# A change to a kernel

A Trainium2 kernel in raw Bass. Each change is traced through the code before it is run; then its result is given, and at the end why.

## The inputs

From the reference program:

~~~python
D_MODEL = 2048
BATCH = 1
SEQ = 256
DEPTH = 1
DEC_BATCH = 8
DEC_SEQ = 8
PAST_LEN = 1024
PAGE_SIZE = 128
HEAD_DIM = 64
ATT_HEADS = (D_MODEL // 2) // HEAD_DIM
ATT_GROUPS = ATT_HEADS // 4
ATT_HPG = ATT_HEADS // ATT_GROUPS
ATT_WIDTH = ATT_HEADS * HEAD_DIM
KV_WIDTH = ATT_GROUPS * HEAD_DIM
N_BRANCH = 3
CMP_BLOCK = 32
CMP_STRIDE = 16
CMP_RATIO = CMP_BLOCK // CMP_STRIDE
CMP_HIDDEN = 256
SEL_BLOCK = 64
N_SEL = 8
WINDOW = 512
Q_BLOCK = 128
HG_KEY = 128
HG_VAL = 128
HG_HEADS = (D_MODEL // 2) // HG_VAL
HG_WIDTH = HG_HEADS * HG_VAL
HG_CHUNK = 64
MIX_WIDTH = ATT_WIDTH + HG_WIDTH
D_FF = 256 * ((8 * D_MODEL // 3 + 255) // 256)
N_BUCKETS = 32
MAX_DISTANCE = 1024
EPS = 1e-6
IN_SPLITS = (ATT_WIDTH, 2 * N_BRANCH * KV_WIDTH, N_BRANCH * ATT_HEADS,
             HG_HEADS * HG_KEY, HG_HEADS * HG_KEY, HG_WIDTH, HG_WIDTH)
D_IN = sum(IN_SPLITS)
kernel_name = 'nsa_hgrn2_macaron_decode_step'
~~~

The reference program's inputs, by name, type and shape:

~~~text
x_prompt: float32 [1, 256, 2048]
x_sample: float32 [8, 8, 2048]
cache_cmp_kv: float32 [1, 80, 128, 2, 4, 64]
cache_slc_kv: float32 [1, 80, 128, 2, 4, 64]
state_win_kv: float32 [1, 8, 512, 2, 4, 64]
state_hgrn: float32 [1, 8, 8, 128, 128]
page_table: int32 [8, 8]
rel_bias_table: float32 [32, 16]
hgrn_lower_bound: float32 [2, 1024]
norm_ffn1: float32 [1, 2048]
w_ffn1_gate_up: float32 [1, 2048, 11264]
w_ffn1_down: float32 [1, 5632, 2048]
norm_mix: float32 [1, 2048]
w_in: float32 [1, 2048, 6704]
q_norm: float32 [1, 4, 4, 64]
k_norm: float32 [1, 3, 4, 64]
w_cmp1: float32 [1, 2, 2, 1024, 256]
b_cmp1: float32 [1, 2, 256]
w_cmp2: float32 [1, 2, 256, 64]
b_cmp2: float32 [1, 2, 64]
attn_out_norm: float32 [1, 1024]
hgrn_out_norm: float32 [1, 8, 128]
w_out: float32 [1, 2048, 2048]
norm_ffn2: float32 [1, 2048]
w_ffn2_gate_up: float32 [1, 2048, 11264]
w_ffn2_down: float32 [1, 5632, 2048]
~~~

## The kernel

This version passes the check below. Parts that the changes do not touch are left out, as marked.

~~~python
from contextlib import ExitStack
import numpy as np
import concourse.bass as bass
from concourse import mybir
F32 = mybir.dt.float32
F32R = mybir.dt.float32r
I32 = mybir.dt.int32
ALU = mybir.AluOpType
ACT = mybir.ActivationFunctionType
AX = mybir.AxisListType
P = 128
D = 2048
KT = D // P
TP, NB, TS = 256, 8, 8
T = TP + NB * TS
DFF = 5632
GROUPS = 2
# ... lines 18 to 20 left out
NPG = PAST // PAGE
HD, HEADS, G = 64, 16, 4
# ... lines 23 to 25 left out
HG = 8
# ... lines 27 to 31 left out
C_CP = C_CS + TS * 64
C_ALL = C_CP + TP * 16
NKS = 1616
# ... lines 35 to 40 stand in the diff
        self.make = make
    def __missing__(self, name):
        self[name] = self.make("s_" + name)
        return self[name]
class Chain:
    def __init__(self, eng, sem):
        self.eng, self.sem, self.base, self.k, self.mark = eng, sem, 0, 0, 0
    def __call__(self, ins):
        ins.then_inc(self.sem, 1)
        self.k += 1
        self.eng.wait_ge(self.sem, self.base + self.k)
# ... lines 52 to 57 left out
def build(nc, io, scr):
    ctx = ExitStack()
    with ctx:
        BASE = 16512
        KB = 1024
        def at(name, off, shape, dt=F32):
            n = 4
            for d in shape[1:]:
                n *= d
            assert off * KB + n <= 207.8 * KB, (name, off, n)
            return nc.alloc_sbuf_tensor_at(name, shape, dt, offset=BASE + -(-int(off * KB) // 32) * 32)
        s = Sems(lambda n: ctx.enter_context(nc.semaphore(n)))
        bank = [ctx.enter_context(nc.psum_tensor(f"bank{i}", [P, 512], F32)) for i in range(8)]
        ident = at("ident", 0, [P, P])
        ones = at("ones", 0.5, [P, P])
        pair_ones = at("pair_ones", 1, [P, P])
        same_gt = at("same_gt", 1.5, [P, P])
        gain1 = at("gain1", 2, [P, KT])
# ... lines 76 to 81 left out
        b1c = at("b1c", 2.3125, [P, 4])
        b2k = at("b2k", 2.34375, [P, 1])
        b2v = at("b2v", 2.375, [64, HD])
        eps_c = at("eps_c", 2.625, [P, 1])
# ... lines 86 to 89 left out
        table = at("table", 3.09375, [33, HEADS])
        ptab = at("ptab", 3.1875, [1, NB * NPG], I32)
# ... lines 92 to 94 left out
        kcs = at("kcs", 4.125, [P, 2, NB * 64])
        vcs = at("vcs", 8.125, [64, NB, G * HD])
        xt = at("xt", 16.125, [P, KT, T])
        xh = at("xh", 36.125, [P, KT, T], F32R)
        xl = at("xl", 56.125, [P, KT, T], F32R)
# ... lines 100 to 105 left out
        sq = at("sq", 195.2, [P, 4, T])
# ... lines 107 to 110 left out
        sqsum = at("sqsum", 202.95, [P, T])
        rt = at("rt", 204.25, [P, T])
        rs = at("rs", 206.5, [P, T])
# ... lines 114 to 120 left out
        xh2 = at("xh2", 140.125, [P, KT, T], F32R)
        xl2 = at("xl2", 160.125, [P, KT, T], F32R)
# ... lines 123 to 142 stand in the diff
        w1p = at("w1p", 90.125, [P, 2, 2, 8, 256])
        chp = at("chp", 122.125, [P, 8, 66])
# ... lines 145 to 187 left out
        am = at("am", 68.125, [P, HG, 64])
        ebl = at("ebl", 67.5, [P, HG, NB])
# ... lines 190 to 196 stand in the diff
        dn = lambda f, g: dict(kind="dn", f=f, g=g, n=2 * KT, body=8, size=HALF * P, m=P)
        phases = [ph(0, g) for g in range(GROUPS) for ph in (gu, dn)]
        phases += [dict(kind="in", t0=0, n=20, body=4, size=D, m=P, col=0),
# ... lines 200 to 204 left out
        for k, ph in enumerate(phases):
# ... lines 206 to 212 left out
        FFN1, MIX_IN, MIX_OUT, FFN2 = phases[:4], phases[4:7], phases[7:8], phases[8:]
        FFN1[-1]["norm"], MIX_OUT[0]["norm"] = 1, 2
        FIRST = dict(h=(hh, hl), sg=sg, ht=ht, tg=tg, tu=tu, rs=rs)
        SECOND = dict(h=(hh2, hl2), sg=sg2, ht=ht2, tg=tg2, tu=tu2, rs=rs2)
# ... lines 217 to 223 stand in the diff
            iters = ph["n"] // ph["body"]
            if ph["norm"]:
                for i in range(iters):
                    do(i, i == iters - 1)
                return
            if iters > 1:
                with eng.Fori(0, iters - 1) as i:
                    do(i, False)
            do(iters - 1, True)
# ... lines 233 to 245 left out
        def load_weights(sp, ph):
            def do(i, last):
                for j in range(ph["body"]):
                    a = ph["n0"] + j
                    sp.wait_ge(s["lo_ready"], a + 1 + ph["body"] * i)
                    dst = wraw[:, a % RAW, 0:ph["size"]].rearrange("p (k m) -> p k m", m=ph["m"])
                    sp.dma_start(dst, w_src(ph, i, j)).then_inc(s[f"raw{a % RAW}"], 16)
            steps(sp, ph, do)
        def split_hi(act, ph, a, i, size):
            act.wait_ge(s[f"raw{a % RAW}"], 16 * (a // RAW + 1) + 16 * (ph["body"] // RAW) * i)
            act.wait_ge(s["tile_done"], a + 1 + ph["body"] * i)
            act.activation(whi[:, a % 2, 0:size], wraw[:, a % RAW, 0:size], ACT.Copy).then_inc(s["hi_ready"], 1)
        def split_lo(dve, ph, a, i, size):
            dve.wait_ge(s["hi_ready"], a + 1 + ph["body"] * i)
            dve.tensor_tensor(wlo[:, a % 2, 0:size], wraw[:, a % RAW, 0:size], whi[:, a % 2, 0:size].bitcast(F32),
                              ALU.subtract).then_inc(s["lo_ready"], 1)
        def size_after(ph, j, last):
            return ph["next"] if last and j == ph["body"] - 1 else ph["size"]
        def act_phase(act, ph):
            def do(i, last):
                for j in range(ph["body"]):
                    a = ph["n0"] + j
                    if size := size_after(ph, j, last):
                        split_hi(act, ph, a + 1, i, size)
                    if ph["kind"] == "gu" and j % 2 == 0:
                        k = ph["pair0"] + j // 2
                        act.wait_ge(s["tg_ready"], k + 1 + 2 * i)
                        act.wait_ge(s["ev"], ph["ev0"] - 1 + j // 2 + 2 * i)
                        act.activation(ph["b"]["sg"][:, k % 2, :], ph["b"]["tg"][:, k % 2, :], ACT.Silu
                                       ).then_inc(s["sg_ready"], 1)
                    if ph["norm"] and (ph["kind"] == "out" or j % 2):
                        q = j if ph["kind"] == "out" else j // 2
# ... lines 278 to 284 stand in the diff
            def do(i, last):
                for j in range(ph["body"]):
# ... lines 287 to 334 left out
        def pe_phase(pe, ph):
            def do(i, last):
                for j in range(ph["body"]):
# ... lines 338 to 348 left out
                    for k in range(kts):
# ... lines 350 to 356 left out
                        mm = pe.matmul(b, wlo[:, a % 2, c], h[:, kk, :], start=False, stop=end)
                    mm.then_inc(s["tile_done"], 1)
            if ph["kind"] == "dn":
                pe.wait_ge(s["ev"], ph["ev0"])
            steps(pe, ph, do)
        def act_split_x(act, k, t):
            hi, lo = NORMS[k]["x"]
            act.activation(hi[:, t, :], xt[:, t, :], ACT.Copy, scale=NORMS[k]["gain"][:, t:t + 1]).then_inc(s["nxh"], 1)
        def dve_split_x(dve, k, t):
            hi, lo = NORMS[k]["x"]
            dve.wait_ge(s["nxh"], KT * k + t + 1)
# ... lines 368 to 410 stand in the diff
        TOK = [(0, P), (P, P), (2 * P, NB * TS)]
        def pe_compress_rows(pe, u, v, src, nch, ready, count):
# ... lines 413 to 427 stand in the diff
                    for j in range(8):
# ... lines 429 to 439 stand in the diff
            else:
                nb, cw = (2, 64) if nch == P else (1, 16)
                for g in range(G):
                    for b in range(nb):
                        o = (g * nb + b) * HD
                        for et in range(2):
                            c0 = g * nch + b * cw
                            mm = pe.matmul(bank[7][0:cw, o:o + HD], hcv[:, et, c0:c0 + cw], w2v[:, 1, et, :],
                                           start=et == 0, stop=et == 1)
                mm.then_inc(s["c_2"], 1)
        def pe_compress_norm(pe, k, nch, kq):
            pe.wait_ge(s["c_sq"], k + 1)
            pe.matmul(bank[6][:, 256:256 + 2 * nch], pair_ones[:, :], kq[1][:, 0:2 * nch], start=True, stop=True
# ... lines 453 to 478 stand in the diff
            for g2 in range(2):
                c = slice(g2 * nch, (g2 + 1) * nch)
                dve.scalar_tensor_tensor(out=dst(g2), in0=kq[0][:, c], scalar=gain_k[:, g2:g2 + 1], in1=kq[3][:, c],
                                         op0=ALU.mult, op1=ALU.mult).then_inc(s["c_kc"], 1)
        def dve_compress_values(dve, u, nch, i):
            dve.wait_ge(s["c_2"], u + 1)
            if nch == P:
                src = bank[7][0:64, :].rearrange("p (g b d) -> p b g d", g=4, b=2)
                for b in range(2):
                    dve.tensor_tensor(vcs[:, bass.ds(2 * i + b, 1), :].rearrange("p o (g d) -> p (o g) d", d=HD),
                                      src[:, b], b2v[:, :].unsqueeze(1).to_broadcast([64, 4, HD]),
                                      ALU.add).then_inc(s["c_vc"], 1)
            else:
# ... lines 492 to 507 stand in the diff
        def act_qk(act):
            act.activation(gsig[:, 0:TP], proj[0:48, T_GATE, 0:TP], ACT.Sigmoid).then_inc(s["g_sig"], 1)
# ... lines 510 to 512 left out
            for x in range(len(QK) + 1):
                if x < len(QK):
                    if x >= 2:
                        act.wait_ge(s["m_ss"], x - 1)
                    act.activation(msq[:, x % 2, :], proj[:, QK[x], :], ACT.Square).then_inc(s["m_sq"], 1)
                if x >= 1:
# ... lines 519 to 521 left out
                    act.activation(mrt[:, (x - 1) % 2, :], bank[(x - 1) % 2][:, 0:T], ACT.Sqrt, scale=1.0 / HD,
                                   bias=eps_c[:, 0:1]).then_inc(s["m_rt"], 1)
# ... lines 524 to 597 left out
        def mix_sync(sp):
# ... lines 599 to 622 left out
            for b in range(NB):
                sp.dma_start(io["o_win_sample"][0, b, 512 - TS:512].rearrange("t v g d -> t (v g d)"),
                             kvt[TS * b:TS * b + TS, 2, 1024:1536]).then_inc(s["kv_out"], 16)
            sp.wait_ge(s["g_sig"], 2)
            sp.dma_start(scr["gates"], gsig[:, TP:T]).then_inc(s["gs_out"], 16)
            sp.wait_ge(s["gs_out"], 16)
# ... lines 629 to 640 stand in the diff
                             ).then_inc(s["tb_ld"], 16)
            for h in range(HEADS):
                r = slice(TS * h, TS * h + TS)
                sp.dma_start(bbr[r, 0:1032], bias_ap(h * C_ALL + 120, [[1, TS], [1, 1032]])).then_inc(s["bb_ld"], 16)
                sp.dma_start(bbr[r, 1032:1552], bias_ap(h * C_ALL + C_WIN, [[1, TS], [1, 520]])).then_inc(s["bb_ld"], 16)
                sp.dma_start(bbr[r, 1552:1616], bias_ap(h * C_ALL + C_CS, [[64, TS], [1, 64]])).then_inc(s["bb_ld"], 16)
            sp.wait_ge(s["a_o"], 16)
            with sp.Fori(0, NB) as b:
                for k in range(NPG):
                    page = sp.value_load(ptab[0:1, bass.ds(NPG * b + k, 1)], min_val=0, max_val=cache_slc.shape[0] - 1)
# ... lines 651 to 655 left out
            sp.wait_ge(s["s_o"], 4 * NB + 1)
# ... lines 657 to 673 left out
        UNITS = [(i, g) for i in range(2) for g in range(G)]
# ... lines 675 to 884 left out
            def do(b, last):
                act.wait_ge(s["s_cm"], b + 1)
                exp(2, 1552, 1616).then_inc(s["s_ce"], 1)
                act.wait_ge(s["s_wm"], b + 1)
                exp(1, 1032, 1552).then_inc(s["s_e"], 1)
                if not last:
                    keys(b + 1)
                act.wait_ge(s["s_sm"], b + 1)
                exp(0, 0, 1032).then_inc(s["s_e"], 1)
                for r in (0, 2):
                    act.wait_ge(s["s_ptr"], 4 * b + r + 1)
                    act.activation(pts[:, r * 512:(r + 1) * 512], bank[r % 2][:, :], ACT.Copy).then_inc(s["s_eva"], 1)
# ... lines 897 to 993 left out
        CH, SUB = 64, 16
        NC = TP // CH
# ... lines 996 to 1353 left out
        def mix_dve(dve):
            link = Chain(dve, s["dve_chain"])
            dve.wait_ge(s["ev"], EV_IN)
# ... lines 1357 to 1364 left out
            dve.sem_inc(s["s_add"], 1)
            dve.sem_inc(s["s_o"], 1)
# ... lines 1367 to 1370 left out
        def mix_pool(pool):
            pool.wait_ge(s["ev"], EV_IN)
            pool.memset(q2[:, :, :, :, :].rearrange("p a b c t -> p (a b c t)"), 0.0).then_inc(s["q2_zero"], 1)
            pool.memset(chp[:, :, 64:66], 0.0).then_inc(s["chp_pad"], 1)
            pool_gates(pool)
# ... lines 1376 to 1432 stand in the diff
            for ph in MIX_OUT + FFN2:
                load_weights(sp, ph)
            mix_sync_end(sp)
# ... lines 1436 to 1441 stand in the diff
                (b2v[:, :], io["b_cmp2"][0, 1].unsqueeze(0).to_broadcast([64, HD])),
                (gain1[:, :], io["norm_ffn1"][0].rearrange("(k p) -> p k", p=P)),
# ... lines 1444 to 1447 left out
                (gain_att[:, :], io["attn_out_norm"][0].rearrange("(k p) -> p k", p=P)),
                (gain_hg[:, :], io["hgrn_out_norm"][0].rearrange("h d -> d h")),
# ... lines 1450 to 1491 stand in the diff
            for ph in MIX_IN:
                act_phase(act, ph)
            mix_act(act)
            split_hi(act, MIX_OUT[0], MIX_OUT[0]["n0"], 0, D)
            for ph in MIX_OUT:
                act_phase(act, ph)
# ... lines 1498 to 1546 stand in the diff
            dve_norm(dve, 1)
# ... lines 1548 to 1553 left out
            dve.wait_ge(s["ev"], FFN2[0]["ev0"])
# ... lines 1555 to 1606 stand in the diff
         ('o_hgrn_sample', (1, NB, HG, P, P))]
def _constants():
# ... lines 1609 to 1619 left out
    seen = np.concatenate([full >= 0, (win >= 0) & (win < 512),
                           np.tile(np.arange(64) < 63, TS), (cp >= 0) & np.tile(np.arange(16) < 15, TP)])
    onehot = np.zeros((33, C_ALL), np.float32)
    onehot[np.where(seen, bucket(dist), 32), np.arange(C_ALL)] = 1.0
# ... lines 1624 to 1630 left out
    cst, bst = 16 * np.arange(64)[:, None], 64 * np.arange(17)[None]
    ov = np.clip(np.minimum(cst + 32, bst + 64) - np.maximum(cst, bst), 0, None) / 32
# ... lines 1633 to 1644 stand in the diff
    for name, shape in _OUTS:
        io[name] = nc.dram_tensor(name, shape, F32, kind="ExternalOutput").ap()
    scr = {"bias": nc.dram_tensor("scratch_bias", (HEADS, C_ALL), F32, kind="Internal").ap(),
# ... lines 1648 to 1651 stand in the diff
~~~

## The check

Each version is built for the chip and then run in the instruction-level simulator with its race detector on. The run must end, and the outputs must be finite and agree with the reference within bounds. A version can fail by a data race, a semaphore race, a deadlock, NaN or inf, wrong values, a read of memory that it has not written, or a refusal by the build. The simulator fills memory that was never written with NaN and refuses most reads of bytes that still belong to an earlier tile. The race detector takes semaphore waits and drains, with what follows from them, as order. Queue order serves between TensorE's matmuls and transposes, except in the row-tile case below; on another engine it does not order a compute instruction's write after an earlier compute instruction's read, whatever the distance. It also counts as data races, when nothing orders them, two engines on one PSUM bank and 32-partition quadrant, reads included; two matmuls from different row tiles of one tiling mode into one bank and quadrant; and two Pool instructions in which different Q7 cores both read or both write the same 16 partitions, the cores being counted from each operand's start partition. A wait on an engine's compute instruction covers its earlier compute instructions. Most reads of SBUF or PSUM bytes last written under another tensor's name are refused, padding included.

## Change 1, to the kernel above

~~~diff
--- before.py
+++ after.py
@@ -35,6 +35,7 @@
 RAW = 4
 SLOTS = 5
 N_SMALL = 21
+NB_ROWS = -(-C_ALL // 512)
 class Sems(dict):
     def __init__(self, make):
         super().__init__()
@@ -123,20 +124,20 @@
         hl2 = at("hl2", 180.125, [P, FG, T], F32R)
         sq2 = at("sq2", 180.125, [P, 4, T])
         sqsum2 = at("sqsum2", 185.25, [P, T])
-        w1 = at("w1", 36.125, [P, 2, 2, 8, 256])
-        rows = at("rows", 68.125, [P, 2, 16, 256])
-        ch = [at(f"ch{v}", 100.125 + 16.25 * v, [P, 8, 520]) for v in range(2)]
-        rows_g = at("rows_g", 140.125, [P, 2, G, 16 * HD])
-        hc = at("hc", 132.75, [P, 2, 512])
-        w2 = at("w2", 136.75, [P, 2, 2, HD])
-        kraw = at("kraw", 189, [P, 256])
-        ksq = at("ksq", 190, [P, 256])
-        krt = at("krt", 191, [P, 256])
-        krs = at("krs", 201.2, [P, 256])
-        kq_s = [kraw, ksq, krt, krs]
-        xin = at("xin", 140.125, [P, 3, D])
+        brow = at("brow", 36.125, [HEADS, C_ALL])
+        w1raw = at("w1raw", 76.125, [P, 8, 2, 256])
+        pages = [at(f"pages{k}", 92.125 + 16 * k, [P, 16, G, 8, 8]) for k in range(2)]
+        sq0 = at("sq0", 124.125, [P, 4, T])
+        sqsum0 = at("sqsum0", 129.25, [P, T])
+        rt0 = at("rt0", 130.5, [P, T])
+        hc = at("hc", 132.125, [P, 2, 512])
+        kq_s = [at(f"kq_s{k}", 136.125 + k, [P, 256]) for k in range(4)]
+        w1h = at("w1h", 140.125, [P, 8, 2, 256], F32R)
+        w1l = at("w1l", 156.125, [P, 8, 2, 256], F32R)
+        chh = at("chh", 172.125, [P, 8, 520], F32R)
+        chl = at("chl", 188.375, [P, 8, 520], F32R)
+        w2 = at("w2", 204.75, [P, 2, 2, HD])
         onehot = at("onehot", 172.125, [33, C_ALL])
-        brow = at("brow", 197.125, [HEADS, 2, 512])
         q2 = at("q2", 36.125, [P, 2, 2, 4, T])
         kvt = at("kvt", 56.125, [P, 3, 12 * P])
         rows_p = at("rows_p", 74.125, [16, G, 16 * HD])
@@ -190,7 +191,6 @@
         ebc = at("ebc", 67.75, [P, 4, HG])
         vm_ = at("vm", 116.125, [64, 2, NB, P])
         s0 = at("s0", 36.125, [P, SLOTS, NB, P])
-        so = at("so", 76.125, [P, 3, D])
         block = ctx.enter_context(nc.Block())
         X = lambda a: a.rearrange("p a b -> p (a b)")
         gu = lambda f, g: dict(kind="gu", f=f, g=g, n=2 * FG, body=4, size=D, m=P)
@@ -217,7 +217,7 @@
         for ph in phases:
             ph["b"] = SECOND if ph.get("f") else FIRST
             ph["x"] = (xh2, xl2) if ph.get("f") else (xh, xl)
-        NORMS = [dict(x=(xh, xl), sq=sq, sum=sqsum, rt=rt, rs=rs, gain=gain1),
+        NORMS = [dict(x=(xh, xl), sq=sq0, sum=sqsum0, rt=rt0, rs=rs, gain=gain1),
                  dict(x=(xh, xl), sq=sq, sum=sqsum, rt=rt, rs=rs, gain=gain_mix),
                  dict(x=(xh2, xl2), sq=sq2, sum=sqsum2, rt=rt2, rs=rs2, gain=gain2)]
         def steps(eng, ph, do):
@@ -278,7 +278,7 @@
                         m = 4 * i + q
                         act.wait_ge(s["ev"], ph["ev0"] + m + 1)
                         act_split_x(act, ph["norm"], m)
-                        act.wait_ge(s["nsum"], KT * (ph["norm"] - 1) + m + 1)
+                        act.wait_ge(s["nsum"], KT * ph["norm"] + m + 1)
                         act.activation(NORMS[ph["norm"]]["sq"][:, q, :], xt[:, m, :], ACT.Square).then_inc(s["nsq"], 1)
             steps(act, ph, do)
         def dve_phase(dve, ph):
@@ -368,43 +368,25 @@
             dve.scalar_tensor_tensor(out=lo[:, t, :], in0=xt[:, t, :], scalar=NORMS[k]["gain"][:, t:t + 1],
                                      in1=hi[:, t, :].bitcast(F32), op0=ALU.mult, op1=ALU.subtract).then_inc(s["nxl"], 1)
         def act_norm(act, k):
-            if k == 0:
-                for t in range(KT):
-                    act_split_x(act, 0, t)
-                    if t >= 4:
-                        act.wait_ge(s["nss"], t - 3)
-                    act.activation(sq[:, t % 4, :], xt[:, t, :], ACT.Square).then_inc(s["nsq"], 1)
-            act.wait_ge(s["nss"], KT + k)
-            act.activation(NORMS[k]["rt"][:, :], bank[4][:, 0:T], ACT.Sqrt, scale=1.0 / D, bias=eps_c[:, 0:1]
+            act.wait_ge(s["nss"], k + 1)
+            act.activation(NORMS[k]["rt"][:, :], bank[7][:, 0:T], ACT.Sqrt, scale=1.0 / D, bias=eps_c[:, 0:1]
                            ).then_inc(s["nrt"], 1)
         def pe_norm(pe, k):
-            if k == 0:
-                for t in range(KT):
-                    pe.wait_ge(s["nsq"], t + 1)
-                    pe.matmul(bank[4][:, 0:T], ones[:, :], sq[:, t % 4, :], start=t == 0, stop=t == KT - 1
-                              ).then_inc(s["nss"], 1)
-            else:
-                pe.wait_ge(s["nsum"], KT * k + 4)
-                pe.matmul(bank[4][:, 0:T], ones[:, :], NORMS[k]["sum"][:, :], start=True, stop=True).then_inc(s["nss"], 1)
-            pe.wait_ge(s["nxl"], KT * (k + 1))
-        def pool_squares(pool, ph):
-            k = ph["norm"]
-            pool.wait_ge(s["ev"], ph["ev0"])
+            pe.wait_ge(s["nsum"], KT * (k + 1) + 4)
+            pe.matmul(bank[7][:, 0:T], ones[:, :], NORMS[k]["sum"][:, :], start=True, stop=True).then_inc(s["nss"], 1)
+        def pool_squares(pool, k):
+            if k:
+                pool.wait_ge(s["ev"], (FFN1[-1], MIX_OUT[0])[k - 1]["ev0"])
             if k == 2:
                 pool.wait_ge(s["x_mix"], KT)
             total, sq_ = NORMS[k]["sum"], NORMS[k]["sq"]
             pool.memset(total[:, :], 0.0).then_inc(s["sq_zero"], 1)
-            pool.wait_ge(s["sq_zero"], k)
-            def do(i, last):
-                for q in range(4):
-                    pool.wait_ge(s["nsq"], KT * k + q + 1 + 4 * i)
-                    pool.wait_ge(s["nsum"], KT * (k - 1) + 4 + q + 4 * i)
-                    pool.tensor_tensor(total[:, :], total[:, :], sq_[:, q, :], ALU.add).then_inc(s["nsum"], 1)
-            steps(pool, ph, do)
+            pool.wait_ge(s["sq_zero"], k + 1)
+            for t in range(KT):
+                pool.wait_ge(s["nsq"], KT * k + t + 1)
+                pool.wait_ge(s["nsum"], KT * k + 4 + t)
+                pool.tensor_tensor(total[:, :], total[:, :], sq_[:, t % 4, :], ALU.add).then_inc(s["nsum"], 1)
         def dve_norm(dve, k):
-            if k == 0:
-                for t in range(KT):
-                    dve_split_x(dve, 0, t)
             dve.wait_ge(s["nrt"], k + 1)
             dve.reciprocal(NORMS[k]["rs"][:, :], NORMS[k]["rt"][:, :]).then_inc(s["nrs"], 1)
             dve.wait_ge(s["nrs"], k + 1)
@@ -413,15 +395,14 @@
             pe.wait_ge(s[ready], count)
             for j in range(8):
                 b = bank[j % 4]
-                pe.wait_ge(s["c_ev" + "ad"[j % 2]], 4 * u + j // 2 + 1)
+                pe.wait_ge(s["c_ev" + "ad"[j % 2]], 4 * (u - 8) + j // 2 + 1)
                 for g in range(G):
-                    tr = pe.transpose(b[:, g * nch:(g + 1) * nch],
-                                      (src[0:nch, v, g] if nch == P else src[:, g])[:, j * P:(j + 1) * P], ident[0:nch, 0:nch])
+                    tr = pe.transpose(b[:, g * nch:(g + 1) * nch], src[:, g][:, j * P:(j + 1) * P], ident[0:nch, 0:nch])
                 tr.then_inc(s["c_tr"], 1)
         def pe_compress(pe, u, v, w1v, chv, hcv, w2v, nch):
             cols = 4 * nch
-            pe.wait_ge(s["c_eva"], 4 * u + 4 + 2)
-            pe.wait_ge(s["c_evd"], 4 * u + 4 + 2)
+            pe.wait_ge(s["c_eva"], 4 * (u - 8) + 4 + 2)
+            pe.wait_ge(s["c_evd"], 4 * (u - 8) + 4 + 2)
             for et in range(2):
                 pe.wait_ge(s["c_silu"], 2 * u + et + 1)
                 for r in range(2):
@@ -429,11 +410,13 @@
                         mm = pe.matmul(bank[4 + et][:, 0:cols], w1v[:, r, j, et * P:(et + 1) * P],
                                        chv[:, j, r:r + cols], start=(r, j) == (0, 0), stop=(r, j) == (1, 7))
                 mm.then_inc(s["c_h"], 1)
+            pe_compress_second(pe, u, v, hcv, w2v, nch)
+        def pe_compress_second(pe, u, v, hcv, w2v, nch):
             pe.wait_ge(s["c_silu"], 2 * u + 4)
             if v == 0:
                 for par in range(2):
                     for et in range(2):
-                        rhs = hcv[:, et, 0:cols].rearrange("p (g q c) -> p g q c", g=2, q=2)[:, :, par, :]
+                        rhs = hcv[:, et, 0:4 * nch].rearrange("p (g q c) -> p g q c", g=2, q=2)[:, :, par, :]
                         mm = pe.matmul(bank[6][64 * par:64 * par + 64, 0:2 * nch], w2v[:, 0, et, :], rhs,
                                        start=et == 0, stop=et == 1)
                 mm.then_inc(s["c_2"], 1)
@@ -453,26 +436,34 @@
                       ).then_inc(s["c_ss"], 1)
         def act_compress_rows(act, u, chv, nch):
             for j in range(0, 8, 2):
-                act.wait_ge(s["c_tr"], 8 * u + j + 17)
+                act.wait_ge(s["c_tr"], 8 * (u - 8) + j + 1)
                 act.activation(chv[:, j, 0:4 * nch], bank[j % 4][:, 0:4 * nch], ACT.Copy).then_inc(s["c_eva"], 1)
         def act_compress(act, u, v, hcv, nch):
             for et in range(2):
-                act.wait_ge(s["c_h"], 2 * u + et + 1)
+                act.wait_ge(s["c_h"], 2 * (u - 8) + et + 1)
                 act.activation(hcv[:, et, 0:4 * nch], bank[4 + et][:, 0:4 * nch], ACT.Silu,
                                bias=b1c[:, 2 * v + et:2 * v + et + 1]).then_inc(s["c_silu"], 1)
         def act_compress_norm(act, k, nch, kq):
+            act_compress_square(act, k, nch, kq)
+            act_compress_root(act, k, nch, kq)
+        def act_compress_square(act, k, nch, kq):
             act.wait_ge(s["c_kr"], k + 1)
             act.activation(kq[1][:, 0:2 * nch], kq[0][:, 0:2 * nch], ACT.Square).then_inc(s["c_sq"], 1)
+        def act_compress_root(act, k, nch, kq):
             act.wait_ge(s["c_ss"], k + 1)
             act.activation(kq[2][:, 0:2 * nch], bank[6][:, 256:256 + 2 * nch], ACT.Sqrt, scale=1.0 / HD,
                            bias=eps_c[:, 0:1]).then_inc(s["c_rt"], 1)
         def dve_compress(dve, u, v, chv, nch):
             for j in range(1, 8, 2):
-                dve.wait_ge(s["c_tr"], 8 * u + j + 17)
+                dve.wait_ge(s["c_tr"], 8 * (u - 8) + j + 1)
                 dve.tensor_copy(chv[:, j, 0:4 * nch], bank[j % 4][:, 0:4 * nch]).then_inc(s["c_evd"], 1)
         def dve_compress_keys(dve, u, k, nch, dst, kq):
+            dve_compress_bias(dve, u, nch, kq)
+            dve_compress_scale(dve, k, nch, dst, kq)
+        def dve_compress_bias(dve, u, nch, kq):
             dve.wait_ge(s["c_2"], u + 1)
             dve.tensor_scalar(kq[0][:, 0:2 * nch], bank[6][:, 0:2 * nch], b2k[:, 0:1], None, ALU.add).then_inc(s["c_kr"], 1)
+        def dve_compress_scale(dve, k, nch, dst, kq):
             dve.wait_ge(s["c_rt"], k + 1)
             dve.reciprocal(kq[3][:, 0:2 * nch], kq[2][:, 0:2 * nch]).then_inc(s["c_rs"], 1)
             dve.wait_ge(s["c_rs"], k + 1)
@@ -492,16 +483,136 @@
                 dve.tensor_tensor(vcp[:, :].rearrange("p (g d) -> p g d", d=HD),
                                   bank[7][0:16, 0:256].rearrange("p (g d) -> p g d", d=HD),
                                   b2v[0:16, :].unsqueeze(1).to_broadcast([16, 4, HD]), ALU.add).then_inc(s["c_vc"], 1)
-        def cached_units(eng, rows_of, rest):
-            rows_of(0, 0)
-            with eng.Fori(0, 3) as i:
-                for v in range(2):
-                    rows_of(2 * i + v + 1, 1 - v)
-                    rest(i, v)
-            rows_of(7, 1)
-            rest(3, 0)
-            rest(3, 1)
-        cache_cmp = io["cache_cmp_kv"][0].rearrange("n (c r) v g d -> n c r v (g d)", r=16)
+        UNITS_C = 8
+        def x_tiles(u):
+            return range(KT * (u - 1) // 6, KT * u // 6) if 1 <= u <= 6 else range(0)
+        def sync_cached(sp):
+            def unit(u):
+                v, i = u // 4, u % 4
+                for k in range(16):
+                    page = sp.value_load(ptab[0:1, 16 * i + k:16 * i + k + 1], min_val=0, max_val=cache_cmp.shape[0] - 1)
+                    if k == 0 and u >= 2:
+                        sp.wait_ge(s["c_lo"], 8 * (u - 1))
+                    sp.dma_start(pages[u % 2][:, k].rearrange("p g j c -> p (g j c)"),
+                                 cache_cmp[bass.ds(page, 1), v].rearrange("n p e -> (n p) e")
+                                 ).then_inc(s[f"rows_ld{u % 2}"], 16)
+            def first_layer(v, half):
+                return sp.dma_start(w1raw[:, 4 * half:4 * half + 4].rearrange("p j r e -> p (j r e)"),
+                                    io["w_first"][v, :, 2048 * half:2048 * half + 2048])
+            sp.dma_start(ident[:, :], io["c_ident"]).then_inc(s["ld_ident"], 16)
+            sp.dma_start(ptab[:, :], io["page_table"].rearrange("b n -> (b n)").unsqueeze(0)).then_inc(s["ld_pt"], 16)
+            first_layer(0, 0).then_inc(s["w1_ld0"], 16)
+            sp.wait_ge(s["ld_pt"], 16)
+            unit(0)
+            first_layer(0, 1).then_inc(s["w1_ld1"], 16)
+            sp.dma_start(xt[:, :, :], io["x_t"].rearrange("(k p) t -> p k t", p=P)).then_inc(s["ld_x"], 16)
+            for u in range(1, UNITS_C):
+                unit(u)
+                if u == 2:
+                    for half in range(2):
+                        sp.wait_ge(s["w1_lo"], 8)
+                        first_layer(1, half).then_inc(s[f"w1_ld{half}"], 16)
+        def act_first_layer(act, v, j):
+            act.wait_ge(s[f"w1_ld{j // 4}"], 16 * v + 16)
+            if v:
+                act.wait_ge(s["c_j"], 8 * 3 + j + 1)
+            act.activation(w1h[:, j], w1raw[:, j], ACT.Copy).then_inc(s["w1_hi"], 1)
+        def dve_first_layer(dve, v, j):
+            dve.wait_ge(s["w1_hi"], 8 * v + j + 1)
+            dve.tensor_tensor(w1l[:, j], w1raw[:, j], w1h[:, j].bitcast(F32), ALU.subtract
+                              ).then_inc(s["w1_lo"], 1)
+        def page_columns(u, j):
+            return pages[u % 2][:, :, :, j, :].rearrange("p n g c -> p g n c")
+        def chunk_columns(a, j):
+            return a[:, j, 0:512].rearrange("p (g n c) -> p g n c", g=G, n=16)
+        def act_cached(act):
+            for u in range(UNITS_C + 1):
+                for t in x_tiles(u):
+                    if t == 0:
+                        act.wait_ge(s["ld_x"], 16)
+                        act.wait_ge(s["b_out"], 16)
+                    act_split_x(act, 0, t)
+                    act.wait_ge(s["nsum"], t + 1)
+                    act.activation(sq0[:, t % 4, :], xt[:, t, :], ACT.Square).then_inc(s["nsq"], 1)
+                for j in range(8) if u < UNITS_C else ():
+                    if u % 4 == 0:
+                        act_first_layer(act, u // 4, j)
+                    if j == 0:
+                        act.wait_ge(s[f"rows_ld{u % 2}"], 256 * (u // 2) + 256)
+                    if u:
+                        act.wait_ge(s["c_j"], 8 * (u - 1) + j + 1)
+                    act.activation(chunk_columns(chh, j), page_columns(u, j), ACT.Copy).then_inc(s["c_hi"], 1)
+                if u == UNITS_C - 1:
+                    act_norm(act, 0)
+                    act.wait_ge(s["c_lo"], 8 * UNITS_C)
+                    split_hi(act, FFN1[0], 0, 0, D)
+                if u:
+                    act.wait_ge(s["c_j"], 8 * u)
+                    if u >= 2:
+                        act.wait_ge(s["c_2"], u - 1)
+                    for et in range(2):
+                        act.activation(hc[:, et, :], bank[cached_bank(u - 1) + et][:, :], ACT.Silu,
+                                       bias=b1c[:, 2 * ((u - 1) // 4) + et:2 * ((u - 1) // 4) + et + 1]
+                                       ).then_inc(s["c_silu"], 1)
+                if 2 <= u < 6:
+                    act_compress_square(act, u - 2, P, kq_s)
+                if 3 <= u < 7:
+                    act_compress_root(act, u - 3, P, kq_s)
+        def cached_bank(u):
+            return 4 - 2 * (u % 2)
+        def dve_cached(dve):
+            for u in range(UNITS_C + 2):
+                for t in x_tiles(u):
+                    dve_split_x(dve, 0, t)
+                for j in range(8) if u < UNITS_C else ():
+                    if u % 4 == 0:
+                        dve_first_layer(dve, u // 4, j)
+                    dve.wait_ge(s["c_hi"], 8 * u + j + 1)
+                    dve.tensor_tensor(chunk_columns(chl, j), page_columns(u, j), chunk_columns(chh, j).bitcast(F32),
+                                      ALU.subtract).then_inc(s["c_lo"], 1)
+                if u == UNITS_C - 1:
+                    dve_norm(dve, 0)
+                    split_lo(dve, FFN1[0], 0, 0, D)
+                if 2 <= u < 6:
+                    dve_compress_bias(dve, u - 2, P, kq_s)
+                elif u >= 6:
+                    dve_compress_values(dve, u - 2, P, u - 6)
+                if 3 <= u < 7:
+                    c = slice((u - 3) * P, (u - 2) * P)
+                    dve_compress_scale(dve, u - 3, P, lambda g2: kcs[:, g2, c], kq_s)
+        def pe_cached(pe):
+            for u in range(UNITS_C):
+                b0 = cached_bank(u)
+                if u >= 2:
+                    pe.wait_ge(s["c_silu"], 2 * u)
+                for j in range(8):
+                    if u % 4 == 0:
+                        pe.wait_ge(s["w1_lo"], 2 * u + j + 1)
+                    pe.wait_ge(s["c_lo"], 8 * u + j + 1)
+                    for r in range(2):
+                        for et in range(2):
+                            e = slice(et * P, (et + 1) * P)
+                            hi, lo = chh[:, j, r:r + 512], chl[:, j, r:r + 512]
+                            pe.matmul(bank[b0 + et][:, :], w1h[:, j, r, e], hi, start=(j, r) == (0, 0), stop=False)
+                            pe.matmul(bank[b0 + et][:, :], w1h[:, j, r, e], lo, start=False, stop=False)
+                            mm = pe.matmul(bank[b0 + et][:, :], w1l[:, j, r, e], hi, start=False, stop=(j, r) == (7, 1))
+                    mm.then_inc(s["c_j"], 1)
+                if u == UNITS_C - 1:
+                    pe_norm(pe, 0)
+                if u:
+                    pe_cached_second(pe, u - 1)
+                if 2 <= u < 6:
+                    if u > 2:
+                        pe.wait_ge(s["c_rt"], u - 2)
+                    pe_compress_norm(pe, u - 2, P, kq_s)
+            pe_cached_second(pe, UNITS_C - 1)
+        def pe_cached_second(pe, u):
+            if 0 < u < 4:
+                pe.wait_ge(s["c_kr"], u)
+            if u > 4:
+                pe.wait_ge(s["c_vc"], 2 * (u - 4))
+            pe_compress_second(pe, u, u // 4, hc, w2, P)
+        cache_cmp = io["cache_cmp"]
         cache_slc = io["cache_slc_kv"][0].rearrange("n t v g d -> n t v (g d)")
         QK = list(range(8)) + [T_SLC, T_SLC + 1, T_WIN, T_WIN + 1]
         EV_IN = MIX_IN[-1]["ev1"]
@@ -629,12 +740,12 @@
             for k, br in enumerate((1, 2, 0)):
                 sp.dma_start(gates_s[:, k, :], scr["gates"].rearrange("(r h) (t b) -> r (h t) b", r=3, b=NB)[br]
                              ).then_inc(s["gs_ld"], 16)
-            sp.wait_ge(s["c_tr"], 8 * 9 + 16)
+            sp.wait_ge(s["c_tr"], 8)
             for g in range(G):
                 sp.dma_start(rows_p[:, g, :].rearrange("c (r d) -> c r d", d=HD), prompt_rows[:, :, 1, g, :]
                              ).then_inc(s["rows_p"], 16)
             sp.wait_ge(s["c_vc"], 9)
-            sp.wait_ge(s["b_all"], 1)
+            sp.wait_ge(s["b_out"], 16)
             sp.dma_start(tb[:, :, :], bias_ap(0, [[1, P], [C_ALL, HEADS], [1, 256]])).then_inc(s["tb_ld"], 16)
             for i in range(2):
                 sp.dma_start(cpb[:, i, :, :], bias_ap(C_CP + i * P * 16, [[16, P], [C_ALL, HEADS], [1, 16]])
@@ -1376,57 +1487,16 @@
             pool_sample(pool)
             pool_hgrn(pool)
             pool_mixnorm(pool)
-        def out_group(idx):
-            return idx // 4, idx % 4
-        def pe_out(pe):
-            pe.wait_ge(s["ev"], phases[-1]["ev1"])
-            for idx in range(12):
-                i, q = out_group(idx)
-                t0, nt = TOK[i]
-                if idx >= 4:
-                    pe.wait_ge(s["y_ev" + "ad"[idx % 2]], idx // 2 - 1)
-                for k in range(4):
-                    tr = pe.transpose(bank[idx % 4][0:nt, k * P:(k + 1) * P], xt[:, 4 * q + k, t0:t0 + nt], ident[:, :])
-                tr.then_inc(s["y_tr"], 1)
-        def copy_out(eng, par, copy):
-            for idx in range(par, 12, 2):
-                i, q = out_group(idx)
-                nt = TOK[i][1]
-                eng.wait_ge(s["y_tr"], idx + 1)
-                copy(so[0:nt, i, q * 512:(q + 1) * 512], bank[idx % 4][0:nt, :]).then_inc(s["y_ev" + "ad"[par]], 1)
         def mix_sync_end(sp):
-            for i, (t0, nt) in enumerate(TOK):
-                sp.wait_ge(s["y_eva"], 2 * i + 2)
-                sp.wait_ge(s["y_evd"], 2 * i + 2)
-                dst = io["o_y_prompt"][0, t0:t0 + nt] if i < 2 else io["o_y_sample"].rearrange("b t d -> (b t) d")
-                sp.dma_start(dst, so[0:nt, i, :]).then_inc(s["y_out"], 16)
-            sp.wait_ge(s["y_out"], 48)
-        def mix_act_end(act):
-            copy_out(act, 0, lambda o, a: act.activation(o, a, ACT.Copy))
-        def mix_dve_end(dve):
-            copy_out(dve, 1, dve.tensor_copy)
-        def mix_pe_end(pe):
-            pe_out(pe)
+            for m0, m1 in ((0, 8), (8, 12), (12, 14), (14, 15), (15, 16)):
+                sp.wait_ge(s["ev"], phases[-1]["ev0"] + m1)
+                sp.dma_start(io["o_y"].rearrange("(k p) t -> p k t", p=P)[:, m0:m1], xt[:, m0:m1, :]).then_inc(s["y_out"], 16)
+            sp.wait_ge(s["y_out"], 16 * 5)
         @block.sync
         def _(sp):
-            sp.dma_start(ident[:, :], io["c_ident"]).then_inc(s["ld_ident"], 16)
-            sp.dma_start(ptab[:, :], io["page_table"].rearrange("b n -> (b n)").unsqueeze(0)).then_inc(s["ld_pt"], 16)
-            sp.wait_ge(s["ld_pt"], 16)
-            with sp.Fori(0, 4) as i:
-                for v in range(2):
-                    for k in range(16):
-                        page = sp.value_load(ptab[0:1, bass.ds(16 * i + k, 1)], min_val=0,
-                                             max_val=cache_cmp.shape[0] - 1)
-                        if k == 0:
-                            sp.wait_ge(s["rows_re"], 2 * i + v + 1)
-                        sp.dma_start(rows[8 * k:8 * k + 8, v, :, :],
-                                     cache_cmp[bass.ds(page, 1), :, :, v, :].rearrange("n c r e -> (n c) r e")
-                                     ).then_inc(s[f"rows_ld{v}"], 16)
-            sp.wait_ge(s["c_tr"], 8 * 8 + 16)
-            for i, (t0, nt) in enumerate(TOK):
-                src = io["x_prompt"][0, t0:t0 + nt] if i < 2 else io["x_sample"].rearrange("b t d -> (b t) d")
-                sp.dma_start(xin[0:nt, i, :], src).then_inc(s["ld_x"], 16)
-            sp.wait_ge(s["c_vc"], 8)
+            sync_cached(sp)
+            sp.wait_ge(s["w1_lo"], 16)
+            sp.wait_ge(s["c_lo"], 8 * (UNITS_C - 1))
             for ph in FFN1 + MIX_IN:
                 load_weights(sp, ph)
             mix_sync(sp)
@@ -1436,6 +1506,7 @@
         @block.scalar
         def _(act):
             small = [
+                (table[0:32, :], io["rel_bias_table"]), (onehot[:, :], io["c_onehot"]),
                 (w2[:, :, :, :].rearrange("p v t d -> p (v t) d"), io["w_cmp2"][0].rearrange("v (t p) d -> p (v t) d", p=P)),
                 (b1c[:, :], io["b_cmp1"][0].rearrange("v (t p) -> p (v t)", p=P)),
                 (b2k[0:64, :], io["b_cmp2"][0, 0].unsqueeze(1)), (b2k[64:128, :], io["b_cmp2"][0, 0].unsqueeze(1)),
@@ -1450,42 +1521,21 @@
                 (lowb[:, :, :], io["hgrn_lower_bound"].rearrange("l (h p) -> p l h", p=P)),
                 (same_gt[:, :], io["c_same"]), (pair_ones[:, :], io["c_pair"]), (mask_s[:, :], io["c_mask"]),
                 (gsel[:, :], io["c_seq"]), (caus[:, 0:64], io["c_causal"]), (overlap[:, :], io["c_overlap"]),
-                (table[0:32, :], io["rel_bias_table"]),
-                (onehot[:, :], io["c_onehot"]),
             ]
-            for dst, src in small:
-                act.dma_start(dst, src, allow_slow_non_contiguous=True).then_inc(s["ld_small"], 16)
+            for n, (dst, src) in enumerate(small):
+                act.dma_start(dst, src, allow_slow_non_contiguous=True).then_inc(s["ld_table" if n < 2 else "ld_small"], 16)
             assert len(small) == N_SMALL
-            act.dma_start(w1[:, :, :, :, :].rearrange("p v r j e -> p (v r) j e"),
-                          io["w_cmp1"][0].rearrange("v r (j p) e -> p (v r) j e", p=P)).then_inc(s["ld_w1"], 16)
-            act.wait_ge(s["ld_small"], 16 * N_SMALL)
-            act.wait_ge(s["consts"], 5)
-            for k in range(-(-C_ALL // 512)):
+            for k in range(NB_ROWS):
                 nk = min(512, C_ALL - 512 * k)
                 act.wait_ge(s["b_mm"], k + 1)
-                if k >= 2:
-                    act.wait_ge(s[f"b_out{k % 2}"], 16 * (k // 2))
-                act.activation(brow[:, k % 2, 0:nk], bank[k % 2][0:HEADS, 0:nk], ACT.Copy).then_inc(s["b_row"], 1)
-                act.wait_ge(s["b_row"], k + 1)
-                act.dma_start(scr["bias"][:, 512 * k:512 * k + nk], brow[:, k % 2, 0:nk]).then_inc(s[f"b_out{k % 2}"], 16)
+                act.activation(brow[:, 512 * k:512 * k + nk], bank[k % 2][0:HEADS, 0:nk], ACT.Copy).then_inc(s["b_row"], 1)
+            act.wait_ge(s["b_row"], NB_ROWS)
+            act.dma_start(scr["bias"], brow[:, :]).then_inc(s["b_out"], 16)
             act.sem_inc(s["c_eva"], 2)
             act.sem_inc(s["c_silu"], 2)
-            def act_unit(i, v):
-                act_compress(act, 2 * i + v, v, hc, P)
-                if v == 0:
-                    act_compress_norm(act, i, P, kq_s)
-            cached_units(act, lambda u, v: act_compress_rows(act, u, ch[v], P), act_unit)
-            for k in range(KT):
-                act.wait_ge(s["x_tr"], k + 1)
-                act.activation(xt[:, k, :], bank[k % 4][:, 0:T], ACT.Copy).then_inc(s["x_ready"], 1)
-            for k in range(2):
-                act.wait_ge(s[f"b_out{k}"], 16 * ((-(-C_ALL // 512) + 1 - k) // 2))
-            act.sem_inc(s["b_all"], 1)
-            act.wait_ge(s["c_kc"], 8)
-            act.wait_ge(s["x_ready"], KT)
-            act.wait_ge(s["c_vc"], 8)
-            split_hi(act, FFN1[0], 0, 0, D)
-            act_norm(act, 0)
+            act.wait_ge(s["ld_small"], 16 * (N_SMALL - 2))
+            act.wait_ge(s["consts"], 3)
+            act_cached(act)
             for ph in FFN1:
                 act_phase(act, ph)
             act_norm(act, 1)
@@ -1498,49 +1548,33 @@
             act_norm(act, 2)
             for ph in FFN2:
                 act_phase(act, ph)
-            mix_act_end(act)
         @block.gpsimd
         def _(pool):
             pool.memset(table[32:33, :], NEG).then_inc(s["consts"], 1)
             pool.wait_ge(s["consts"], 1)
             pool.memset(ones[:, :], 1.0).then_inc(s["consts"], 1)
             pool.memset(eps_c[:, :], EPS).then_inc(s["consts"], 1)
-            pool.memset(ch[0][:, :, 512:520], 0.0).then_inc(s["consts"], 1)
-            pool.memset(ch[1][:, :, 512:520], 0.0).then_inc(s["consts"], 1)
-            pool.wait_ge(s["consts"], 5)
-            pool.sem_inc(s["rows_re"], 2)
-            with pool.Fori(0, 4) as i:
-                for v in range(2):
-                    pool.wait_ge(s[f"rows_ld{v}"], 256 * i + 256)
-                    pool.wait_ge(s["c_tr"], 16 * i + 8 * v + 8)
-                    view = rows[:, v].rearrange("p r (g d) -> p g r d", d=HD)
-                    pool.tensor_tensor(rows_g[:, v].rearrange("p g (r d) -> p g r d", d=HD), view,
-                                       ones[:, 0:64].unsqueeze(1).unsqueeze(1).to_broadcast([P, G, 16, HD]), ALU.mult
-                                       ).then_inc(s["rows_re"], 1)
+            pool.sem_inc(s["nsum"], 4)
+            pool_squares(pool, 0)
             for b in range(NB):
                 pool.dma_start(io["o_win_sample"][0, b, 0:512 - TS].rearrange("t v g d -> t (v g d)"),
                                io["state_win_kv"][0, b, TS:512].rearrange("t v g d -> t (v g d)")
                                ).then_inc(s["win_moved"], 16)
-            pool.sem_inc(s["nsum"], 4)
-            pool_squares(pool, FFN1[-1])
+            pool_squares(pool, 1)
             mix_pool(pool)
-            pool_squares(pool, MIX_OUT[0])
+            pool_squares(pool, 2)
             pool.wait_ge(s["win_moved"], 16 * NB)
         @block.vector
         def _(dve):
             dve.sem_inc(s["c_evd"], 2)
             dve.sem_inc(s["lo_ready"], 4)
             dve.sem_inc(s["ev"], 4)
-            dve.wait_ge(s["consts"], 5)
-            dve.wait_ge(s["ld_small"], 16 * N_SMALL)
-            def dve_unit(i, v):
-                if v == 0:
-                    dve_compress_keys(dve, 2 * i, i, P, lambda g2: kcs[:, g2, bass.ds(i * P, P)], kq_s)
-                else:
-                    dve_compress_values(dve, 2 * i + 1, P, i)
-            cached_units(dve, lambda u, v: dve_compress(dve, u, v, ch[v], P), dve_unit)
-            split_lo(dve, FFN1[0], 0, 0, D)
-            dve_norm(dve, 0)
+            dve.wait_ge(s["consts"], 3)
+            dve.wait_ge(s["ld_small"], 16 * (N_SMALL - 2))
+            dve.wait_ge(s["b_mm"], NB_ROWS)
+            for a in (chh, chl):
+                dve.memset(a[:, :, 512:520].bitcast(F32), 0.0).then_inc(s["ch_pad"], 1)
+            dve_cached(dve)
             for ph in FFN1:
                 dve_phase(dve, ph)
             dve.wait_ge(s["ev"], MIX_IN[0]["ev0"])
@@ -1555,52 +1589,41 @@
             dve_norm(dve, 2)
             for ph in FFN2:
                 dve_phase(dve, ph)
-            mix_dve_end(dve)
         @block.tensor
         def _(pe):
             pe.sem_inc(s["tile_done"], 2)
-            pe.sem_inc(s["c_tr"], 16)
-            pe.wait_ge(s["ld_ident"], 16)
-            pe.wait_ge(s["ld_small"], 16 * N_SMALL)
-            pe.wait_ge(s["consts"], 5)
-            for k in range(-(-C_ALL // 512)):
+            pe.wait_ge(s["ld_table"], 32)
+            pe.wait_ge(s["consts"], 3)
+            for k in range(NB_ROWS):
                 nk = min(512, C_ALL - 512 * k)
                 if k >= 2:
                     pe.wait_ge(s["b_row"], k - 1)
                 pe.matmul(bank[k % 2][0:HEADS, 0:nk], table[:, :], onehot[:, 512 * k:512 * k + nk], start=True, stop=True
                           ).then_inc(s["b_mm"], 1)
-            pe.wait_ge(s["b_row"], -(-C_ALL // 512))
-            pe.wait_ge(s["ld_w1"], 16)
-            def pe_unit(i, v):
-                pe_compress(pe, 2 * i + v, v, w1[:, v], ch[v], hc, w2, P)
-                if v == 0:
-                    pe_compress_norm(pe, i, P, kq_s)
-            cached_units(pe, lambda u, v: pe_compress_rows(pe, u, v, rows_g, P, "rows_re", u + 3), pe_unit)
-            pe.wait_ge(s["ld_x"], 48)
-            for k in range(KT):
-                if k >= 4:
-                    pe.wait_ge(s["x_ready"], k - 3)
-                for i, (t0, nt) in enumerate(TOK):
-                    tr = pe.transpose(bank[k % 4][:, t0:t0 + nt], xin[0:nt, i, k * P:(k + 1) * P], ident[0:nt, 0:nt])
-                tr.then_inc(s["x_tr"], 1)
-            pe_norm(pe, 0)
+            pe.wait_ge(s["b_row"], NB_ROWS)
+            pe.wait_ge(s["ld_ident"], 16)
+            pe.wait_ge(s["ld_small"], 16 * (N_SMALL - 2))
+            pe.wait_ge(s["ch_pad"], 2)
+            pe_cached(pe)
+            pe.wait_ge(s["nxl"], KT)
             for ph in FFN1:
                 pe_phase(pe, ph)
             pe_norm(pe, 1)
+            pe.wait_ge(s["nxl"], 2 * KT)
             for ph in MIX_IN:
                 pe_phase(pe, ph)
             mix_pe(pe)
             for ph in MIX_OUT:
                 pe_phase(pe, ph)
             pe_norm(pe, 2)
+            pe.wait_ge(s["nxl"], 3 * KT)
             for ph in FFN2:
                 pe_phase(pe, ph)
-            mix_pe_end(pe)
-_INS = ['x_prompt', 'x_sample', 'cache_cmp_kv', 'cache_slc_kv', 'state_win_kv', 'state_hgrn', 'page_table',
+_INS = ['cache_slc_kv', 'state_win_kv', 'state_hgrn', 'page_table',
         'rel_bias_table', 'hgrn_lower_bound', 'norm_ffn1', 'w_ffn1_gate_up', 'w_ffn1_down', 'norm_mix', 'w_in',
         'q_norm', 'k_norm', 'w_cmp1', 'b_cmp1', 'w_cmp2', 'b_cmp2', 'attn_out_norm', 'hgrn_out_norm', 'w_out',
         'norm_ffn2', 'w_ffn2_gate_up', 'w_ffn2_down']
-_OUTS = [('o_y_prompt', (1, TP, D)), ('o_y_sample', (NB, TS, D)), ('o_cmp_prompt', (1, 1, TP, 2, G, HD)),
+_OUTS = [('o_y', (D, T)), ('o_cmp_prompt', (1, 1, TP, 2, G, HD)),
          ('o_slc_prompt', (1, 1, TP, 2, G, HD)), ('o_win_prompt', (1, 1, TP, 2, G, HD)),
          ('o_hgrn_prompt', (1, 1, HG, P, P)), ('o_cmp_sample', (1, NB, TS, 2, G, HD)),
          ('o_slc_sample', (1, NB, TS, 2, G, HD)), ('o_win_sample', (1, NB, 512, 2, G, HD)),
@@ -1633,12 +1656,18 @@
     ov[63] = 0
     return {"c_ident": np.eye(P, dtype=np.float32), "c_same": same, "c_pair": pair, "c_mask": mask.astype(np.float32),
             "c_seq": seq, "c_causal": causal, "c_overlap": ov.astype(np.float32), "c_onehot": onehot}
+def _layouts(inputs):
+    x = np.concatenate([np.asarray(inputs[n]).reshape(-1, D) for n in ("x_prompt", "x_sample")])
+    c = np.asarray(inputs["cache_cmp_kv"])[0].reshape(-1, 8, 8, 2, 2, G, HD)
+    w = np.asarray(inputs["w_cmp1"])[0].reshape(2, 2, 8, P, 256)
+    return [("w_first", np.ascontiguousarray(w.transpose(0, 3, 2, 1, 4).reshape(2, P, 4096))), ("x_t", np.ascontiguousarray(x.T)),
+            ("cache_cmp", np.ascontiguousarray(c.transpose(0, 4, 3, 6, 5, 2, 1).reshape(-1, 2, P, G * 64)))]
 def kernel(**inputs):
     import concourse.bacc as _bacc
     from concourse.bass_utils import run_bass_kernel_spmd as _run
     nc = _bacc.Bacc("TRN2", target_bir_lowering=False, num_devices=1)
     arrays, io = {}, {}
-    named = [(n, np.ascontiguousarray(inputs[n])) for n in _INS] + list(_constants().items())
+    named = [(n, np.ascontiguousarray(inputs[n])) for n in _INS] + list(_constants().items()) + _layouts(inputs)
     for name, a in named:
         arrays[f"in_{name}"] = a
         io[name] = nc.dram_tensor(f"in_{name}", a.shape, mybir.dt.from_np(a.dtype), kind="ExternalInput").ap()
@@ -1648,4 +1677,5 @@
            "gates": nc.dram_tensor("scratch_gates", (48, NB * TS), F32, kind="Internal").ap()}
     build(nc, io, scr)
     r = _run(nc, [arrays], core_ids=[0])
-    return tuple(r.results[0][name] for name, _ in _OUTS)
+    y = np.ascontiguousarray(r.results[0]["o_y"].T)
+    return (y[:TP].reshape(1, TP, D), y[TP:].reshape(NB, TS, D)) + tuple(r.results[0][name] for name, _ in _OUTS[1:])
~~~

### Trace

1. The diff, in order.
 - Buffers: `brow` whole at 36.125. New `w1raw`, `pages0/1`, `sq0`, `sqsum0`, `rt0`, `hc`, `kq_s`, `w1h`, `w1l`, `chh`, `chl`, `w2`; `so` and `xin` go.
 - Norms: total on Pool into `sum`, one matmul to bank 7, read by ACT; `nss` counts norms.
 - Prompt compress: counts rebased to `u - 8`.
 - The compress functions are split into second, square, root, bias and scale.
 - New `sync_cached`, `act_cached`, `dve_cached`, `pe_cached` replace `cached_units`. Hidden banks are 4,5 for even u and 2,3 for odd u. Keys use bank 6, values bank 7.
 - `mix_sync` waits `c_tr` 8 and `b_out` 16. The output stage becomes DMAs of `xt`.
 - Constants, inputs, host layouts and outputs are rearranged.

2. Space. `w1raw` 76.125+16=92.125; pages end at 108.125 and 124.125; `sq0` ends 129.125; `sqsum0` 129.25 to 130.5; `rt0` to 131.75; `hc` to 136.125; `kq_s` to 140.125; `w1h` 156.125; `w1l` 172.125; `chh` is 8*520*4=16640 bytes, ending 188.375; `chl` 204.625; `w2` 204.75 to 205.75. `rs` ends at 207.75, below 207.8. No overlap among the new live buffers.

3. Does `chh` land on `onehot` (172.125) while PE reads it? DVE's pad memset follows `dve.wait_ge(s["b_mm"], NB_ROWS)`, and ACT passed every `b_mm` too. Closed. `xh` lies on `brow`: ACT waits `b_out` 16 at t==0, and DVE's `xl` writes follow through `nxh`. Closed.

4. Cached pipeline counts. PE at u=2 waits `c_silu` 4: initial 2 plus unit 0's two. At u=7 it waits 14: 2 plus units 0 to 5. ACT copies at u wait `c_j` 8(u-1)+j+1, the same column j of the previous unit, so `chh` is free; DVE's `chl` writes inherit that through `c_hi`. `pages[u%2]` refills after `c_lo` 8(u-1), which covers unit u-2. `rows_ld` is waited at 256 per use and cannot be refilled earlier. No deadlock here.

5. Norm 0 counts. `nsum` starts at 4 and Pool adds 16, and PE waits `KT * 1 + 4` = 20. ACT at u=7 waits `nss` 1, and PE reaches that matmul after unit 7's products, which need only `c_lo` 64 and `c_silu` 14. It runs.

6. Bank 6 on the key path. PE iteration u runs `pe_cached_second(u-1)`, then `pe_compress_norm(u-2)`. At u=2: second(1) writes bank 6 columns 0:256 and raises `c_2` to 2. Then norm(0) waits `c_sq` 1 and writes bank 6 columns 256:512. DVE at u=3 runs `dve_compress_bias(dve, 1, ...)`, which waits `c_2` 2 and reads bank 6. Is that read ordered after norm(0)? DVE's other waits at u=3 are `c_hi` 25 to 32. The ACT copies behind them wait `c_j` 17 to 24, the matmuls of PE iteration 2, which precede second(1) and norm(0). `nxh` adds only `nsum` from Pool. Nothing carries `c_ss` 1 to DVE before the read. In the other direction, norm(0) waits only for `c_sq` 1, which follows bias(0), not bias(1). So a PE write and a DVE read of bank 6, all quadrants, have no order. The Trainium skill's PSUM page says two engines on one bank and quadrant collide even at disjoint columns, and that software must guard by bank and quadrant.

7. `kq_s[1]`. ACT at u=3 runs square(1) before root(0). Square(1) waits `c_kr` 2, raised by bias(1), which follows `c_2` 2. PE's norm(0) reads `kq[1]` after raising `c_2` 2. ACT's other waits there are `c_j` 24 and `c_2` 2; `c_ss` 1 is waited only in root(0), after the overwrite. So ACT's write of `kq[1]` is unordered with PE's read of it.

8. Bank 6 again: PE second(2) at u=3 waits `c_silu` 8 and `c_kr` 2, then writes columns 0:256. ACT root(0) at u=3 reads columns 256:512 after `c_ss` 1. `c_silu` 8 precedes root(0) on ACT, and `c_kr` 2 says nothing of it. PE's `c_rt` wait for u=3 comes after second(2). Another unordered pair.

9. Values in `kq_s[0]`. DVE at u=3 writes unit 1 with bias(1), then scale(0) reads `kq[0]` in `in0=kq[0][:, c]`. Is that unit 0? No: `kq_s[0]` is one buffer, so unit 0's keys are computed from unit 1's raw keys with unit 0's root. The read follows `c_rt` 1, which ACT raises after square(1) and so after `c_kr` 2; it is ordered but wrong. The same holds for scale(1) and scale(2); scale(3) at u=6 has no bias before it.

10. Bank 7 at the end. PE at u=6 puts unit 5's values there. PE at u=7 runs `pe_norm(pe, 0)` into bank 7 columns 0:320 with only `nsum` 20 waited. DVE reads unit 5 in iteration 7 after `dve_norm(dve, 0)`, which needs `nrt`, hence this very matmul. So five of the eight 64-column blocks of unit 5 hold sums of squares. Second(6) waits `c_vc` 4, so later units are safe. Wrong, and finite.

11. Handover to FFN1. `split_hi` follows `c_lo` 64 and the weight loads follow `w1_lo` 16 and `c_lo` 56, which covers `w1raw` and `pages0`. The exact places of `wraw`, `whi` and `wlo` are left out; no verdict rests on them. `w2` meets `rt` only at norm 1, after all cached reads.

12. Tail. `mix_sync_end` waits `ev0 + m1` for each slice and `y_out` 80 for five DMAs. `y_out` is waited only at its full total, so it is sound. The host transposes `o_y` back. `c_tr` 8 matches one prompt unit with the initial 16 removed.

13. Weighing. Steps 6 to 8 are accesses that no wait orders, first met at u=3 on every schedule in which the detector follows waits. Steps 9 and 10 would give finite wrong numbers, seen only when outputs are compared. The forecast is a data race first, on bank 6 or `kq_s[1]`, with wrong values behind it.

Verdict before the run: it fails with a data race (chance of passing: 3 in 100).

### Result

The version failed with a data race.

~~~text
PsumBankConflict: PSUM bank conflict (core 0): DVE READ(bank6) and the earlier PE WRITE(bank6) both use PSUM bank 6, partitions 0-31, and nothing orders them: the earlier instruction is PE instruction #310 and engine DVE is only synchronized with PE instructions through #309.
Prior Instruction I-8146 :  PE Matmult wait:S[s_c_sq]>=1 out=[dt.float32@bank6_set+256:[[512, 128], [1, 256]]] in=[dt.float32@kq_s1_113_set:[[256, 128], [1, 256]], dt.float32@pair_ones_51_set:[[128, 128], [1, 128]]] start_tensor_calc=True stop_tensor_calc=True tile_size=(128, 128) tile_position=(0, 0)  update:S[s_c_ss]++1
Current Instruction I-5461 : DVE TensorScalarPtr wait:S[s_c_2]>=2 out=[dt.float32@kq_s0_112_set:[[256, 128], [1, 256]]] in=[dt.float32@bank6_set:[[512, 128], [1, 256]], dt.float32@b2k_61_set:[[1, 128], [1, 1]]] op0=AluOpType.add reverse0=False op1=AluOpType.bypass reverse1=False apply_transpose=False is_tensor_scalar_addr=False is_scalar_tensor_tensor=False is_tensor_tensor_scan=False negate_second_output=False  update:S[s_c_kr]++1
~~~

## Trying a fix

Step 6 found it: I-8146 is `norm(0)` writing bank 6, I-5461 is `bias(1)`, released by `s_c_2` >= 2. The repair must serialise each key unit through bank 6 and `kq_s`, curing steps 7 to 9, and protect unit 5 in bank 7, step 10.

~~~diff
--- before.py
+++ after.py
@@ -556,7 +556,5 @@
                                        ).then_inc(s["c_silu"], 1)
                 if 2 <= u < 6:
-                    act_compress_square(act, u - 2, P, kq_s)
-                if 3 <= u < 7:
-                    act_compress_root(act, u - 3, P, kq_s)
+                    act_compress_norm(act, u - 2, P, kq_s)
         def cached_bank(u):
             return 4 - 2 * (u % 2)
@@ -571,14 +569,13 @@
                     dve.tensor_tensor(chunk_columns(chl, j), page_columns(u, j), chunk_columns(chh, j).bitcast(F32),
                                       ALU.subtract).then_inc(s["c_lo"], 1)
+                if 2 <= u < 6:
+                    c = slice((u - 2) * P, (u - 1) * P)
+                    dve_compress_keys(dve, u - 2, u - 2, P, lambda g2: kcs[:, g2, c], kq_s)
+                    dve.wait_ge(s["c_kc"], 2 * (u - 1))
+                elif u >= 6:
+                    dve_compress_values(dve, u - 2, P, u - 6)
                 if u == UNITS_C - 1:
                     dve_norm(dve, 0)
                     split_lo(dve, FFN1[0], 0, 0, D)
-                if 2 <= u < 6:
-                    dve_compress_bias(dve, u - 2, P, kq_s)
-                elif u >= 6:
-                    dve_compress_values(dve, u - 2, P, u - 6)
-                if 3 <= u < 7:
-                    c = slice((u - 3) * P, (u - 2) * P)
-                    dve_compress_scale(dve, u - 3, P, lambda g2: kcs[:, g2, c], kq_s)
         def pe_cached(pe):
             for u in range(UNITS_C):
@@ -599,15 +596,14 @@
                     mm.then_inc(s["c_j"], 1)
                 if u == UNITS_C - 1:
+                    pe.wait_ge(s["c_vc"], 4)
                     pe_norm(pe, 0)
+                if 2 <= u < 6:
+                    pe_compress_norm(pe, u - 2, P, kq_s)
                 if u:
                     pe_cached_second(pe, u - 1)
-                if 2 <= u < 6:
-                    if u > 2:
-                        pe.wait_ge(s["c_rt"], u - 2)
-                    pe_compress_norm(pe, u - 2, P, kq_s)
             pe_cached_second(pe, UNITS_C - 1)
         def pe_cached_second(pe, u):
             if 0 < u < 4:
-                pe.wait_ge(s["c_kr"], u)
+                pe.wait_ge(s["c_rt"], u)
             if u > 4:
                 pe.wait_ge(s["c_vc"], 2 * (u - 4))
~~~

Bank 6 now passes in turn from second(k) to bias(k), norm(k), root(k) and, through `c_rt` k + 1, second(k + 1). The `c_kc` wait frees `kq_s` for DVE's next writes. Values of unit 5 leave bank 7 before norm 0, and `c_silu` 16 holds second(6) behind ACT's read. All waits are met by earlier work, so no deadlock is expected. The risk is a fault in left-out lines or at the handover to FFN1. Chance of passing: 77 in 100.

The patched version passed the check.

The pass confirms that the combined patch is race-free and agrees with the reference in the simulator; the patched version was not run on a chip. It cures the fault. The reordering, the `c_rt` and `c_kc` waits and the bank 7 hunk were not tested alone. It gives up the deferral of root and scale by one iteration: for units 0 to 3 root now waits in the same iteration for PE's norm matmul.

## Why change 1 failed

The rule is the check's and the Trainium skill's PSUM page's: accesses by two engines to one bank and quadrant need an order, even at disjoint columns. In the passing kernel `dve_compress_keys` waited `c_rt` for one key unit before the bias of the next, and that wait follows root, `c_ss` and the norm matmul. A chip would be exposed: that page reports error 1004 and wrong reads when such accesses overlap.

The trace in hindsight. Step 6 decided it and named the very pair. The failing run settles step 6 only; steps 7 to 10 describe further faults that were not run to a message.

The patched version has none of them. Root(0) waits `c_ss` 1 before square(1) overwrites `kq[1]`. Second(k) for the key units 1 to 3 waits `c_rt` k, so ACT has read bank 6. Scale(0) and its `c_kc` 2 wait precede bias(1). In bank 7, PE waits `c_vc` 4 before norm 0, and DVE reads unit 5 before it waits for that norm. Both halves are needed: with the wait on PE alone, DVE would wait `nrt` before it could raise `c_vc` to 4, a deadlock.

Step 11 left the places of `wraw`, `whi` and `wlo` open, as unprinted.

To carry over. When a per-unit chain is split and pipelined across iterations, list each engine's accesses to every shared PSUM bank and single scratch buffer, and check that waits order the previous unit's last write or read before the next unit's first access that conflicts with it; the rest of the next unit may start earlier. A semaphore raised just before a second matmul into the same bank does not cover that matmul.
